# A change to a kernel

A Trainium2 kernel in raw Bass. Each change is traced through the code before it is run; then its result is given, and at the end why.

## The inputs

From the reference program:

~~~python
D_MODEL = 1024
BATCH = 1
SEQ = 256
DEPTH = 2
EPS = 1e-6
D_FF = -(-8 * D_MODEL // (3 * 256)) * 256
POOL_WINDOWS = (2, 4, 8, 16)
POOL_WIDTH = D_MODEL // 2
POOL_GROUP = POOL_WIDTH // len(POOL_WINDOWS)
HGRN_HEADS = 4
HGRN_DK = 128
HGRN_DV = (D_MODEL // 2) // HGRN_HEADS
HGRN_CHUNK = 64
HGRN_KW = HGRN_HEADS * HGRN_DK
HGRN_VW = HGRN_HEADS * HGRN_DV
HYB_IN = POOL_WIDTH + 2 * HGRN_KW + 2 * HGRN_VW
HYB_OUT = POOL_WIDTH + HGRN_VW
DIL_GROUPS = ((128, 1), (512, 4), (2048, 16))
ATT_HEADS_PER_GROUP = 8
ATT_HEAD_DIM = 64
ATT_GROUP_WIDTH = ATT_HEADS_PER_GROUP * ATT_HEAD_DIM
N_ATT_HEADS = len(DIL_GROUPS) * ATT_HEADS_PER_GROUP
ATT_QKV = 3 * len(DIL_GROUPS) * ATT_GROUP_WIDTH
ATT_OUT = ATT_GROUP_WIDTH
REL_BUCKETS = 32
REL_MAX_DIST = 2048
N_HYB = (DEPTH + 1) // 2
N_ATT = DEPTH // 2
HEAD_DIM = 128
BLOCK = 128
GRID_W = 64
NEG_INF = -1e30
RET_HEADS = D_MODEL // 256
RET_DK = 128
RET_DV = 256
RET_CHUNK = 128
RET_THETA = 10000.0
SWA_KV_HEADS = 2
def setup_inputs(seed=0):
    out = dict(first_inputs(seed))
    for name, value in second_inputs(seed + 1).items():
        if name != "x":
            out[name + "_2"] = value
    return out
def setup_inputs(seed=0):
    import zlib
    import numpy as np
    out = dict(_drawn_inputs(seed))
    spreads = {}
    factors = {'ret_norm_2': 4.264,
     'swa_q_norm_2': 8.0,
     'swa_k_norm_2': 8.0,
     'swa_sink_2': 8.0,
     'ax_q_norm_2': 8.0,
     'ax_k_norm_2': 8.0}
    for name, (base, spread) in spreads.items():
        noise = np.random.default_rng([zlib.crc32(name.encode()), seed]).standard_normal(out[name].shape)
        drawn = base * np.exp(spread * noise) if base else spread * noise
        out[name] = __import__('jax').numpy.asarray(drawn.astype(out[name].dtype))
    for name, factor in factors.items():
        out[name] = (out[name] * factor).astype(out[name].dtype)
    return out
~~~

## The kernel

This version passes the check below. Parts that the changes do not touch are left out, as marked.

~~~python
from contextlib import ExitStack
import concourse.bass as bass
from concourse import mybir
F32 = mybir.dt.float32
F32R = mybir.dt.float32r
ALU = mybir.AluOpType
ACT = mybir.ActivationFunctionType
AX = mybir.AxisListType.X
P = 128
S = 256
D = 1024
KD = D // P
# ... lines 13 to 18 left out
RAW = 6
HALF = 1024
# ... lines 21 to 23 left out
DG, DH, DE = 3, 8, 64
DIL_SCALE = DE ** -0.5
HEAD_SCALE = P ** -0.5
VLEN_DIL, VLEN_SWA = 384, 512
PHASES = [("hyb_in", 10), ("hyb_out", 4), ("ffn0", 3 * NG1), ("qkv", 18), ("att_out", 2), ("ffn1", 3 * NG1),
          ("even_in", 18), ("even_out", 8), ("mlp0", 2 * NG2), ("odd_in", 6), ("odd_out", 4), ("mlp1", 2 * NG2)]
FIRST, _n = {}, 0
ADA_FIRST = 8
EARLY = 3
for _name, _k in PHASES:
    FIRST[_name] = _n
# ... lines 35 to 62 left out
def program(nc, t):
    with ExitStack() as ctx:
        s = {name: ctx.enter_context(nc.semaphore(name)) for name in SEMS}
        raw_in = [s[f"raw_in{i}"] for i in range(RAW)]
# ... lines 67 to 70 left out
        ps = ctx.enter_context(nc.psum_tensor("ps", [P, 8, 512], F32))
        raw = sb(ctx, "raw", [P, RAW, 2 * HALF])
# ... lines 73 to 77 left out
        hhi, hlo = hboth[:, 0, :, :], hboth[:, 1, :, :]
        sb(ctx, "skew_end", [P, 32])
        cols = sb(ctx, "cols", [P, NCOLS])
        ident = sb(ctx, "ident", [P, P])
        ones = sb(ctx, "ones", [P, P])
        scol = sb(ctx, "scol", [P, 8, KD])
        shcol = sb(ctx, "shcol", [P, 8, KD])
        sc = sb(ctx, "sc", [P, KD])
        stat = sb(ctx, "stat", [P, 16])
        small = sb(ctx, "small", [P, 6, 16])
        diag = sb(ctx, "diag", [P, P])
        with ExitStack() as first:
            ada_ring = sb(first, "ada_ring", [P, 2, 4, 512])
            acc_a = sb(first, "acc_a", [P, 6 * 512])
            gg = sb(first, "gg", [P, 2, D])
            grow = sb(first, "grow", [P, D])
            with ExitStack() as r:
                xn1 = sb(r, "xn1", [P, 2, D])
                h321 = sb(r, "h321", [P, 2, 512])
                vtab = sb(r, "vtab", [33, 24 + 8])
                voh = sb(r, "voh", [33, 3 * VLEN_DIL + VLEN_SWA])
                vrow = sb(r, "vrow", [8, 3 * VLEN_DIL + VLEN_SWA])
# ... lines 100 to 106 left out
            with ExitStack() as r:
                f1 = sb(r, "f1", [P, 12, S])
                tok1 = sb(r, "tok1", [P, 2, 1024])
# ... lines 110 to 155 left out
        def flat(bank, n=2):
            return ps[:, bank:bank + n, :].rearrange("p a b -> p (a b)")
        def col(name, i=0, n=1):
            return cols[:, COLS[name] + i:COLS[name] + i + n]
# ... lines 160 to 190 left out
        def turned_ps(j, k):
            banks = TURN_BANKS[j]
            second = banks[k] in banks[:k]
            return ps[:, banks[k], second * S:(second + 1) * S]
        def bank_last(j, k):
            return max(i for i in range(KD) if TURN_BANKS[j][i] == TURN_BANKS[j][k])
        def h32_slot(j, k):
            return xn_of(j)[1][:, (k // 2) % 2, (k % 2) * S:(k % 2 + 1) * S]
        def splits_after(j, k):
            if j == 0:
                return [(k + 1) // 2] if k in (1, 3, 5) else []
            at = (3, 7) if j % 2 == 0 else (7, 7)
            return [next_halves(j)[i] for i in range(2) if at[i] == k]
        def next_halves(j):
            H0 = Y_DONE[j - 1]
            return H0 + 2, H0 + 3
        UP_BANK = (0, 2, 0)
        def parts_of(bank):
            return ps[:, bank:bank + 2, :].rearrange("p f (h t i) -> p f i t h", h=2, i=2)
# ... lines 210 to 219 stand in the diff
        def dl_tile1(hd):
            return flat(3 + 3 * hd)[:, 0:768]
        def dl_tile0(hd):
            return ps[:, 5, P:512] if hd else flat(3, 3)[:, 768:1152]
# ... lines 224 to 231 left out
        def hgrn_level(lv):
            m = 2 ** lv // 2
            bufs = [(bandqk[:, 0:1024], bandqk[:, 1024:2048]),
                    (pooled[:, :, :].rearrange("p a b -> p (a b)"), sq1[:, :, :].rearrange("p a b -> p (a b)"))]
            cur, nxt = [[a.rearrange("p (b two m) -> p b two m", two=2, m=m) for a in bufs[(lv + i + 1) % 2]]
                        for i in range(2)]
# ... lines 238 to 244 stand in the diff
        def hgrn_factors(lv):
            if lv % 2 or lv == 0:
                return bandqk[:, 0:1024], bandqk[:, 1024:2048]
            return pooled[:, :, :].rearrange("p a b -> p (a b)"), sq1[:, :, :].rearrange("p a b -> p (a b)")
        def src_cols(w, col0, kh):
            return w[kh * 512:(kh + 1) * 512, bass.ds(col0, 512)].rearrange("(k p) n -> p k n", p=P), 4
# ... lines 251 to 256 left out
        HYB = [("A", 0, 0), ("B", 1024, 4), ("B", 512, 0), ("A", 1536, 512), ("B", 2048, 8)]
        QKV_B = [("B", 0, 0), ("B", 512, 4), ("B", 1024, 8)]
        QKV_A = [("A", 3072, 0), ("A", 3584, 512), ("A", 4096, 1024)]
        EVEN = [("M", 4096, (24, 1024)), ("B", 3072, 16), ("B", 3584, 20), ("A", 1024, 0), ("A", 1536, 512),
                ("B", 0, 0), ("B", 512, 4), ("B", 2048, 8), ("B", 2560, 12)]
        ODD_Q = [("B", 0, 0), ("B", 512, 4)]
        ODD_K, ODD_V = 1024, 1280
# ... lines 264 to 279 stand in the diff
                for b, (_, col0, _) in enumerate(blocks):
                    for kh in range(2):
                        load(n + 2 * b + kh, it, src_cols(w, col0 + step * it, kh))
            def swiglu(n, layer):
                wi, wo = ffn_in[layer], ffn_out[layer]
                load(n, 0, src_up(wi, 0))
                load(n + 1, 0, src_up(wi, FF))
                with sp.Fori(0, (NG1 - 1) // 2) as i:
# ... lines 288 to 292 left out
            def mlp(n, layer, iters):
                wi, wo = up2[layer], down2[layer]
                load(n, 0, src_up(wi, 0))
                with sp.Fori(0, iters) as i:
                    for j in range(3):
                        load(n + 1 + 2 * j, i, src_up(wi, (3 * i + j + 1) * GW))
                        load(n + 2 + 2 * j, i, src_down(wo, (3 * i + j) * GW))
                for g in range(3 * iters, NG2):
# ... lines 301 to 311 stand in the diff
            swiglu(FIRST["ffn0"], 0)
            with sp.Fori(0, 2) as i:
                proj(FIRST["qkv"], t["att_w_qkv"][0], QKV_B, i, 1536)
            proj(FIRST["qkv"] + 12, t["att_w_qkv"][0], QKV_A)
            for c in range(2):
                load(FIRST["att_out"] + c, 0, src_down(t["att_w_out"][0], c * 2 * P))
# ... lines 318 to 328 left out
            for i in range(4):
                tt, c = i // 2, slice((i % 2) * 512, (i % 2 + 1) * 512)
                sp.wait_ge(s["x_ready"], 4 * 7 + i + 1)
                sp.dma_start(t["out"][0, tt * P:(tt + 1) * P, c], x[:, tt, c]).then_inc(s["out_done"], 16)
            sp.wait_ge(s["out_done"], 64)
        @block.gpsimd
        def _(pool):
# ... lines 336 to 360 left out
            pool.wait_ge(s["ada_used"], ADA_FIRST)
# ... lines 362 to 375 left out
            pool.wait_ge(s["hlo_ready"], 8 * 3)
# ... lines 377 to 380 left out
                src = bass.AP(t["vec_dil"].tensor, t["vec_dil"].offset + h * VLEN_DIL,
                              [[1, P], [DH * VLEN_DIL, DG], [1, S]])
                pool.dma_start(dbias[:, h % 2, :, :], src).then_inc(DL_BIAS[h % 2], 16)
            pool.wait_ge(s["hlo_ready"], 8 * 5)
# ... lines 385 to 398 left out
        def _(act):
            A = nc.scalar
            def split(H, it=0):
                if isinstance(it, int) and H >= HALVES:
                    return
                n, h = H // 2, H % 2
                if h == 0:
                    act.wait_ge(raw_in[slot(n)], in_count(n) + 16 * it)
                if H >= 4:
                    act.wait_ge(s["pe_used"], H - 3 + 12 * it)
                A.copy(whi[:, H % 4, :], raw[:, slot(n), h * HALF:(h + 1) * HALF]).then_inc(s["hi_ready"], 1)
            def evac(b, done, kind, dst, f, tok, it=0, per=0):
                act.wait_ge(s["pe_used"], done + 12 * it)
                pair = pair_of(b)
                if kind == "B":
                    out = f[:, bass.ds(dst + per * it, 4), :].rearrange("p a (i t) -> p a i t", i=2)
                    A.copy(out, unpaired(flat(pair), 4)).then_inc(s["proj_free"], 1)
                elif kind == "A":
                    A.copy(tok[:, :, dst:dst + 512].rearrange("p a (i t) -> p a i t", i=2),
                           unpaired(flat(pair), 2)).then_inc(s["proj_free"], 1)
                else:
                    A.copy(f[:, dst[0]:dst[0] + 2, :].rearrange("p a (i t) -> p a i t", i=2),
                           unpaired(ps[:, pair, :], 2))
                    A.copy(tok[:, :, dst[1]:dst[1] + 256].rearrange("p a (i t) -> p a i t", i=2),
                           unpaired(ps[:, pair + 1, :], 2)) \
                        .then_inc(s["proj_free"], 1)
            def proj(name, blocks, f, tok, at=0, it=0, per=0, last=None):
                for b, (kind, _, dst) in enumerate(blocks):
                    for q in range(4):
                        if b == last and q == 3:
                            evac(BLOCK0[name] + at + b, 2 * FIRST[name] + 4 * (at + b + 1), kind, dst, f, tok, it, per)
                        split(2 * (FIRST[name] + 2 * (at + b)) + 4 + q, it)
                    if b != last:
                        evac(BLOCK0[name] + at + b, 2 * FIRST[name] + 4 * (at + b + 1), kind, dst, f, tok, it, per)
# ... lines 433 to 435 left out
            def rsqrt(dst, src, scale, sem_ln, n_ln, sem_r):
                A.activation(dst, src, ACT.Ln, bias=eps[:, 0:1], scale=scale).then_inc(sem_ln, 1)
                act.wait_ge(sem_ln, n_ln)
                A.activation(dst, dst, ACT.Exp, scale=-0.5).then_inc(sem_r, 1)
# ... lines 440 to 449 left out
            def square_x(j, i):
                c = slice((i % 2) * 512, (i % 2 + 1) * 512)
                act.wait_ge(s["x_ready"], 4 * (j - 1) + i + 1) if j else act.wait_ge(s["x_in"], 16)
                A.activation(xn_of(j)[0][:, i // 2, c], x[:, i // 2, c], ACT.Square,
                             accum_out=stat[:, 4 + i:5 + i]).then_inc(s["ssq_x"], 1)
            def root(dst, half, total, sem_mean, n, sem_root):
                act.wait_ge(s[sem_mean], n)
                small_n[0] += 1
                A.activation(dst, half, ACT.Ln, bias=total, scale=1.0 / D).then_inc(s["act_step"], 1)
                act.wait_ge(s["act_step"], small_n[0])
                A.activation(dst, dst, ACT.Exp, scale=-0.5).then_inc(s[sem_root], 1)
# ... lines 461 to 464 left out
            def root_x(j, tt):
                act.wait_ge(s["ssq_x"], 4 * j + 2 * tt + 2)
                root(small[:, 5, 3 + tt:4 + tt], stat[:, 5 + 2 * tt:6 + 2 * tt], small[:, 5, 7 + tt:8 + tt],
                     "mean_x", 2 * j + tt + 1, "root_x")
            def norms(j):
                if j in (1, 2, 3, 4):
                    square_y(j - 1, 0)
                    square_y(j - 1, 1)
                    root_y(j - 1, 0)
                    square_y(j - 1, 2)
                    if j != 3:
                        square_x(j, 0)
                    square_y(j - 1, 3)
                    root_y(j - 1, 1)
                    if j == 3:
                        square_x(j, 0)
                else:
                    square_x(j, 0)
                square_x(j, 1)
                root_x(j, 0)
                square_x(j, 2)
                square_x(j, 3)
# ... lines 487 to 493 stand in the diff
                        A.copy(hhi[:, k, :], h32_slot(j, k)).then_inc(s["hhi_ready"], 1)
                    elif j < 4:
                        act.wait_ge(s["turned"], 8 * j + bank_last(j, k) + 1)
                        if k >= 4:
                            act.wait_ge(s["hlo_ready"], 8 * j + k - 3)
                        A.activation(h32_slot(j, k), turned_ps(j, k), ACT.Identity, bias=shcol[:, j, k:k + 1],
                                     scale=scol[:, j, k:k + 1])
                        A.activation(hhi[:, k, :], turned_ps(j, k), ACT.Identity, bias=shcol[:, j, k:k + 1],
                                     scale=scol[:, j, k:k + 1]).then_inc(s["hhi_ready"], 1)
                    else:
                        act.wait_ge(s["turned"], 8 * j + bank_last(j, k) + 1)
                        A.activation(hhi[:, k, :], turned_ps(j, k), ACT.Copy,
                                     scale=scol[:, j, k:k + 1]).then_inc(s["hhi_ready"], 1)
                    for H in splits_after(j, k):
                        split(H)
            def swiglu(n, call):
                H0, G = 2 * n, NG1 * call
                def body(g, it=0, before=range(2), after=range(2, 6)):
# ... lines 512 to 521 left out
                    A.copy(hidhi1[:, g % 2, :], hid1[:, g % 2, :]).then_inc(s["hhid_hi"], 1)
# ... lines 523 to 535 left out
            def swiglu_summed(n):
# ... lines 537 to 540 left out
                def high(g, it=0):
# ... lines 542 to 544 left out
                    A.copy(hidhi1[:, g % 2, :], hid1[:, g % 2, :]).then_inc(s["hhid_hi"], 1)
# ... lines 546 to 596 left out
            act.dma_start(ident[:, :], t["ident"]).then_inc(s["const_in"], 16)
            act.dma_start(vtab[:, :], t["vtab"]).then_inc(s["const_in"], 16)
            act.dma_start(voh[:, :], t["voh"]).then_inc(s["const_in"], 16)
            act.wait_ge(s["cols_in"], 16)
# ... lines 601 to 625 stand in the diff
            act.dma_start(masks[:, :, :], t["masks"]).then_inc(s["band_in"], 16)
            act.dma_start(bandqk[:, :], t["band"]).then_inc(s["band_in"], 16)
# ... lines 628 to 634 stand in the diff
                                 scale=-1.0).then_inc(s["sig_ready"], 1)
                    act.wait_ge(s["sig_ready"], 1)
                    A.activation(fl[:, 1024:2048], fl[:, 1024:2048], ACT.Sigmoid).then_inc(s["sig_ready"], 1)
                    tables(SILU)
                    act.wait_ge(s["pool_d"], 1)
                    A.copy(pooled[:, :, :].rearrange("p a b -> p (a b)"), flat(6)).then_inc(s["pool_dc"], 1)
                    act.wait_ge(s["lb_done"], 1)
                    act.wait_ge(s["sig_ready"], 2)
                    for h in range(HL):
                        a = h * S
                        A.activation(bandqk[:, 1024 + a:1024 + a + S], sq1[:, h, :], ACT.Copy,
                                     scale=small[:, 4, 4 + h:5 + h])
                        ins = A.activation(fl[:, 1024 + a:1024 + a + S], fl[:, 1024 + a:1024 + a + S], ACT.Identity,
                                           bias=small[:, 4, h:h + 1], scale=small[:, 4, 4 + h:5 + h])
                    ins.then_inc(s["hg_prep"], 1)
# ... lines 650 to 652 left out
            for g in range(4):
                A.activation(y1[:, g, :], ps[:, 6 + g // 2, (g % 2) * S:(g % 2 + 1) * S], ACT.Copy,
                             scale=col("pool_scale", g)).then_inc(s["pool_yc"], 1)
            def level_copies(lv):
# ... lines 657 to 663 left out
                A.copy(kn[:, :, 1, :], k4[:, :, 1, :]).then_inc(s["hg_copied"], 1)
            def merge_blocks(lv):
# ... lines 666 to 669 left out
                for i in range(P // (2 * m)):
                    r, c = slice(2 * m * i, 2 * m * i + m), slice(2 * m * i + m, 2 * m * (i + 1))
                    ins = A.copy(att1[r, :, c], scores[r, :, c])
                ins.then_inc(s["hg_merged"], 1)
# ... lines 674 to 688 left out
            A.copy(att1o[:, :, :].rearrange("p a b -> p (a b)"), ps[:, 2, :]).then_inc(s["hg_merged"], 1)
# ... lines 690 to 717 left out
            def dl_exp(p, hd, tt):
                a, n, k = (0, 768, 4 * p + 2 * hd) if tt else (768, 384, 4 * p + 2 * hd + 1)
                act.wait_ge(s["dl_z"], k + 1)
                A.activation(prob2[:, p % 2, hd, a:a + n], prob2[:, p % 2, hd, a:a + n], ACT.Exp, scale=-1.0,
                             bias=small[:, 0, k:k + 1], accum_out=small[:, 1, k:k + 1]).then_inc(s["dl_e"], 1)
# ... lines 723 to 779 left out
            def sw_exp(h):
# ... lines 781 to 785 left out
                A.activation(small[:, 3, 2 * h:2 * h + 2], small[:, 0, 2 * h:2 * h + 2], ACT.Exp,
                             bias=sinkt[:, h:h + 1]).then_inc(s["sw_sink"], 1)
# ... lines 788 to 949 left out
            def ax_exp(h):
# ... lines 951 to 953 left out
                for u in range(2):
                    A.activation(prob3[:, h % 3, u * S:(u + 1) * S], ps[:, h % 2, u * S:(u + 1) * S], ACT.Exp,
                                 bias=small[:, 0, 2 * h + u:2 * h + u + 1],
# ... lines 957 to 1008 left out
            A.activation(rs3[:, 0, :], rs3[:, 0, :], ACT.Exp, scale=-0.5).then_inc(s["ax_r"], 1)
# ... lines 1010 to 1035 left out
        def _(dve):
            V = nc.vector
            steps = [0]
            def link(ins):
                steps[0] += 1
                ins.then_inc(s["dve_step"], 1)
                dve.wait_ge(s["dve_step"], steps[0])
            def split(H, it=0):
                if isinstance(it, int) and H >= HALVES:
                    return
                n, h = H // 2, H % 2
                dve.wait_ge(s["hi_ready"], H + 1 + 12 * it)
                V.tensor_tensor(wlo[:, H % 4, :], raw[:, slot(n), h * HALF:(h + 1) * HALF],
                                whi[:, H % 4, :].bitcast(F32), ALU.subtract).then_inc(s["lo_ready"], 1)
            def ada_item(acc, b, n, k, it=0, bias=None):
                kh, kk = k // 4, k % 4
# ... lines 1052 to 1054 left out
                if k == 0 and bias is not None:
                    dve.wait_ge(s[f"wrow_in{bias}"], 16)
                    ins = V.scalar_tensor_tensor(out=out, in0=ada_ring[:, kh, kk, :], scalar=sc[:, k:k + 1],
                                                 in1=gg[:, bias, n:n + 512], op0=ALU.mult, op1=ALU.add)
                elif k == 0:
                    ins = V.tensor_scalar(out, ada_ring[:, kh, kk, :], sc[:, k:k + 1], None, ALU.mult)
                else:
                    dve.wait_ge(s["ada_step"], 8 * b + k + 16 * it)
                    ins = V.scalar_tensor_tensor(out=out, in0=ada_ring[:, kh, kk, :], scalar=sc[:, k:k + 1],
                                                 in1=out, op0=ALU.mult, op1=ALU.add)
                ins.then_inc(s["ada_step"], 1)
# ... lines 1066 to 1076 stand in the diff
                    else:
                        ins = V.scalar_tensor_tensor(out=out, in0=w, scalar=sc[:, k:k + 1], in1=out, op0=ALU.mult,
# ... lines 1079 to 1086 stand in the diff
            def mod_cols(j, bank):
                dve.wait_ge(s["cols_sum"], 4 + j)
                V.tensor_tensor(shcol[:, j, :], ps[:, bank, 0:8], col("b_shift", 8 * j, 8), ALU.add)
                link(V.tensor_tensor(scol[:, j, :], ps[:, bank, 8:16], col("b_scale", 8 * j, 8), ALU.add))
# ... lines 1091 to 1097 stand in the diff
                V.tensor_tensor(gg[:, j % 2, :], flat(bank), gg[:, j % 2, :], ALU.add).then_inc(s["gate_added"], 1)
            def gate_gain(j):
                dve.wait_ge(s["gate_added"], j - 1)
                dve.wait_ge(s["grow_in"], 16 * (j + 1))
                V.tensor_tensor(gg[:, j % 2, :], gg[:, j % 2, :], grow[:, :], ALU.mult).then_inc(s["gates_ready"], 1)
            def mod_gate(j, bank):
                gate_add(j, bank)
                gate_gain(j)
            def whole_gate(j, bank):
                dve.wait_ge(s["gates_sum"], j + 1)
                dve.wait_ge(s["grow_in"], 16 * (j + 1))
                V.tensor_tensor(gg[:, j, :], flat(bank), grow[:, :], ALU.mult).then_inc(s["gates_ready"], 1)
# ... lines 1110 to 1112 left out
            def mean_y(p, tt):
                dve.wait_ge(s["ssq_y"], 4 * p + 2 * tt + 1)
                V.tensor_scalar(small[:, 5, 5 + tt:6 + tt], stat[:, 2 * tt:2 * tt + 1], 1.0 / D, EPS, ALU.mult,
                                ALU.add).then_inc(s["mean_y"], 1)
            def mean_x(j, tt):
                dve.wait_ge(s["ssq_x"], 4 * j + 2 * tt + 1)
                V.tensor_scalar(small[:, 5, 7 + tt:8 + tt], stat[:, 4 + 2 * tt:5 + 2 * tt], 1.0 / D, EPS, ALU.mult,
                                ALU.add).then_inc(s["mean_x"], 1)
# ... lines 1121 to 1127 left out
            def update_x(p, i):
# ... lines 1129 to 1131 left out
                V.scalar_tensor_tensor(out=x[:, tt, cols_of(i)], in0=xn_of(p)[1][:, i % 2, :],
                                       scalar=r_y[:, tt:tt + 1], in1=x[:, tt, cols_of(i)], op0=ALU.mult,
                                       op1=ALU.add).then_inc(s["x_ready"], 1)
# ... lines 1135 to 1139 left out
            def scaled_x(j):
                dve.wait_ge(s["root_x"], 2 * j + 1)
                V.tensor_scalar(xn_of(j)[0][:, 0, :], x[:, 0, :], r_x[:, 0:1], None, ALU.mult) \
                    .then_inc(s["xn_ready"], 1)
            def scaled_diag(j):
                dve.wait_ge(s["root_x"], 2 * j + 2)
                V.tensor_scalar(diag[:, :], ident[:, :], r_x[:, 1:2], None, ALU.mult).then_inc(s["diag_ready"], 1)
# ... lines 1147 to 1172 left out
            def pre(j):
                def shifted(k):
                    dve.wait_ge(s["turned"], 8 * j + bank_last(j, k) + 1)
                    if k >= 4:
                        dve.wait_ge(s["hlo_ready"], 8 * j + k - 3)
                    V.tensor_scalar(h32_slot(j, k), turned_ps(j, k), scol[:, j, k:k + 1], shcol[:, j, k:k + 1],
                                    ALU.mult, ALU.add).then_inc(s["h32_ready"], 1)
                if j < 4:
                    shifted(1)
                for k in range(KD):
                    lo = hlo[:, k, :]
                    hi = hhi[:, k, :].bitcast(F32)
                    if j < 4:
                        dve.wait_ge(s["hhi_ready"], 8 * j + k + 1)
                        V.tensor_tensor(lo, h32_slot(j, k), hi, ALU.subtract).then_inc(s["hlo_ready"], 1)
                        if k % 2 == 0 and k + 3 < KD:
                            shifted(k + 3)
                    else:
                        dve.wait_ge(s["hhi_ready"], 8 * j + bank_last(j, k) + 1)
                        V.scalar_tensor_tensor(out=lo, in0=turned_ps(j, k), scalar=scol[:, j, k:k + 1], in1=hi,
                                               op0=ALU.mult, op1=ALU.subtract).then_inc(s["hlo_ready"], 1)
                    for H in splits_after(j, k):
                        split(H)
            def proj(name, blocks, at=0, it=0):
                for b in range(len(blocks)):
                    for q in range(4):
                        split(2 * (FIRST[name] + 2 * (at + b)) + 4 + q, it)
# ... lines 1200 to 1240 left out
            def swiglu_summed(n):
                H0, G = 2 * n, NG1
                def gate_sum(g, it=0):
                    dve.wait_ge(s["pe_used"], H0 + 2 if isinstance(it, int) and g == 0 else H0 + 6 * g + 12 * it)
                    V.tensor_reduce(in_order(tmp1[:, g % 2, :], 2), parts_of(0), AX, ALU.add).then_inc(s["gate_sum"], 1)
                def value_sum(g, it=0):
                    dve.wait_ge(s["pe_used"], H0 + 4 if isinstance(it, int) and g == 0 else H0 + 6 * g + 2 + 12 * it)
                    V.tensor_reduce(in_order(hid1[:, g % 2, :], 2), parts_of(2), AX, ALU.add).then_inc(s["val_sum"], 1)
# ... lines 1249 to 1253 left out
                def low(g, it=0):
                    dve.wait_ge(s["hhid_hi"], G + g + 1 + 2 * it)
                    V.tensor_tensor(hidlo1[:, g % 2, :], hid1[:, g % 2, :], hidhi1[:, g % 2, :].bitcast(F32),
                                    ALU.subtract).then_inc(s["hhid_lo"], 1)
# ... lines 1258 to 1286 left out
            def mlp(n, call, iters):
# ... lines 1288 to 1292 left out
                def body(g, it=0, splits=range(4)):
                    dve.wait_ge(s["mhid_hi"], G + g + 1 + 3 * it)
                    V.tensor_tensor(hidlo2[:, g % 3, :], hid2[:, g % 3, :], hidhi2[:, g % 3, :].bitcast(F32),
                                    ALU.subtract).then_inc(s["mhid_lo"], 1)
# ... lines 1297 to 1315 left out
            V.memset(ones[:, :], 1.0)
            V.memset(shcol[:, :, :], 0.0)
            V.memset(small[:, 5, :], EPS).then_inc(s["one_ready"], 1)
            dve.wait_ge(s["cols_in"], 16)
            dve.wait_ge(s["one_ready"], 1)
            V.tensor_copy(scol[:, 4:8, :].rearrange("p a b -> p (a b)"), col("g_two", 0, 32))
            link(V.tensor_scalar(col("ax_q"), col("ax_q"), HEAD_SCALE, None, ALU.mult))
# ... lines 1323 to 1337 stand in the diff
            link(V.tensor_tensor(lbt[:, 4:8], stat[:, 12:16], lbt[:, 0:4], ALU.mult))
            link(V.tensor_tensor(lbt[:, 0:4], lbt[:, 4:8], lbt[:, 4:8], ALU.subtract))
            link(V.tensor_scalar(lbt[:, 0:4], lbt[:, 0:4], 0.0, None, ALU.max))
# ... lines 1341 to 1347 stand in the diff
            for q in range(4):
                split(2 * (FIRST["hyb_in"] + 4) + 4 + q)
                if q == 1:
                    ada_part(acc_a, 2, 512 * 2, 0)
# ... lines 1352 to 1364 left out
            def level(lv):
# ... lines 1366 to 1377 left out
                V.tensor_tensor(tot[1][:, 0:nb], t3[:, :, 0], t3[:, :, 1], ALU.mult).then_inc(s["hg_step"], 1)
# ... lines 1379 to 1405 left out
            for c in range(2):
                dve.wait_ge(s["hyb_hi"], c + 2)
                V.tensor_tensor(hlo[:, 4 + 2 * c:6 + 2 * c, :], y1[:, 4 + 2 * c:6 + 2 * c, :],
                                hhi[:, 4 + 2 * c:6 + 2 * c, :].bitcast(F32), ALU.subtract).then_inc(s["hyb_lo"], 1)
# ... lines 1410 to 1428 left out
            def dl_scores(p, hd):
# ... lines 1430 to 1434 left out
                for tt, a, n in ((1, 0, 768), (0, 768, 384)):
# ... lines 1436 to 1440 left out
                    V.tensor_tensor_reduce(out=out.rearrange("p (g s) -> p g s", g=DG), in0=src, in1=win,
                                           scale=-DIL_SCALE, scalar=3.0e38, op0=ALU.add, op1=ALU.min,
# ... lines 1443 to 1513 left out
            def sw_divide(h):
# ... lines 1515 to 1519 left out
                for u in range(2):
                    p = prob3[:, h % 3, u * S:(u + 1) * S]
                    ins = V.tensor_scalar(p, p, small[:, 4, 2 * h + u:2 * h + u + 1], None, ALU.mult)
# ... lines 1523 to 1706 left out
            def ax_divide(h):
                dve.wait_ge(s["ax_e"], 2 * h + 2)
                link(V.reciprocal(small[:, 4, 2 * h:2 * h + 2], small[:, 1, 2 * h:2 * h + 2]))
                for u in range(2):
                    p = prob3[:, h % 3, u * S:(u + 1) * S]
                    ins = V.tensor_scalar(p, p, small[:, 4, 2 * h + u:2 * h + u + 1], None, ALU.mult)
# ... lines 1713 to 1778 left out
        def _(pe):
            def mm(out, lhsT, rhs, first=True, last=True):
                return pe.matmul(out, lhsT, rhs, start=first, stop=last, skip_group_check=True)
# ... lines 1782 to 1792 left out
            def half(H, it, k):
# ... lines 1794 to 1797 left out
            def proj(name, blocks, at=0, it=0, j=None):
                for i, (kind, _, _) in enumerate(blocks):
                    b = BLOCK0[name] + at + i
                    pair = pair_of(b)
                    H0 = 2 * (FIRST[name] + 2 * (at + i))
                    if b >= 3:
                        pe.wait_ge(s["proj_free"], free_for(b) + 3 * it)
                    for h in range(4):
                        proj_half(kind, pair, H0 + h, h, it, j if i == 0 else None)
            def proj_half(kind, pair, H, h, it=0, j=None, parts=(0, 1)):
                wh, wl = half(H, it, 2)
                for kk in parts:
                    k = 2 * h + kk
                    if j is not None:
                        turned_in(j, k)
                    first, last = k == 0, k == KD - 1
                    if kind in "BM":
                        for ft in range(4 if kind == "B" else 2):
                            c = slice(ft * P, (ft + 1) * P)
                            m = three(ps[:, pair + ft // 2, (ft % 2) * S:(ft % 2 + 1) * S],
                                      wh[:, kk, c], wl[:, kk, c], paired(hhi[:, k, :]), paired(hlo[:, k, :]),
                                      first and ft % 2 == 0, last and ft % 2 == 1)
                    if kind in "AM":
                        for tt in range(2):
                            ts = slice(tt * P, (tt + 1) * P)
                            c = slice(0, 512) if kind == "A" else slice(256, 512)
                            out = ps[:, pair + tt, :] if kind == "A" else \
                                ps[:, pair + 1, tt * S:(tt + 1) * S]
                            m = three(out, hhi[:, k, ts], hlo[:, k, ts], paired(wh[:, kk, c]), paired(wl[:, kk, c]),
                                      first and (kind == "A" or tt == 0), last and (kind == "A" or tt == 1))
                if parts[-1] == 1:
                    m.then_inc(s["pe_used"], 1)
# ... lines 1830 to 1896 left out
            def turn(j, warm=0):
                xn, _ = xn_of(j)
                keep_warm(warm, {1: 1, 2: 5, 3: 1, 4: 0}.get(j, 3))
                pe.wait_ge(s["xn_ready"], j + 1)
                for k in range(KD):
                    pe.transpose(turned_ps(j, k)[:, 0:P], xn[:, 0, k * P:(k + 1) * P], ident[:, :])
                pe.wait_ge(s["diag_ready"], j + 1)
                turn_second(j, range(4 if j >= 4 else KD))
            def turn_second(j, parts):
                for k in parts:
                    mm(turned_ps(j, k)[:, P:S], x[:, 1, k * P:(k + 1) * P], diag[:, :]).then_inc(s["turned"], 1)
# ... lines 1908 to 1969 left out
                    for g in range(3):
                        body(g, i)
                for g in range(3 * iters, NG2):
                    body(g)
# ... lines 1974 to 2015 stand in the diff
                for i in range(2):
                    m = mm(ps[:, 6 + g // 2, (g % 2) * S:(g % 2 + 1) * S], tok1[:, i, g * P:(g + 1) * P],
                           bandqk[:, (i * 4 + g) * S:(i * 4 + g + 1) * S], i == 0, i == 1)
            m.then_inc(s["pool_d"], 1)
            proj("hyb_in", HYB[2:3], 2)
            qs = f1[:, 0:4, :].rearrange("p a b -> p (a b)")
            def level_scores(lv):
                QG, KR = hgrn_factors(lv)
                bank = hgrn_bank(lv)
# ... lines 2025 to 2086 left out
            for i in range(16):
                m = mm(ps[:, 0, i:i + P], acc_a[:, 1024 + i * P:1024 + (i + 1) * P], ones[:, :])
                for k in PE_LAST if i >= 12 else ():
                    m = mm(ps[:, 0, i:i + P], ada_ring[:, 1, k - 4, (i - 12) * P:(i - 11) * P],
                           sc[:, k:k + 1].to_broadcast([P, P]), False, True)
            m.then_inc(s["ada_step"], len(PE_LAST))
            mm(ps[:, 1, 0:P], ident[:, :], ident[:, :]).then_inc(s["cols_sum"], 1)
            turn(1)
            swiglu(FIRST["ffn0"], 0, 1)
            pe.wait_ge(s["gates_ready"], 2)
# ... lines 2097 to 2103 stand in the diff
            proj("qkv", QKV_A[0:2], 6)
            pe.wait_ge(s["ada_step"], 8 * 20)
            pe.wait_ge(s["proj_free"], 12)
            sum_gates(acc_a, 4 * 512, 3)
# ... lines 2108 to 2506 left out
def constants():
# ... lines 2508 to 2520 left out
    voh = np.zeros((33, 3 * VLEN_DIL + VLEN_SWA), f)
    voh[32] = NEG
# ... lines 2523 to 2560 left out
def layout(v):
# ... lines 2562 to 2566 left out
    parts = {
# ... lines 2568 to 2575 left out
    vtab = np.concatenate([tables, np.ones((1, 32), tables.dtype)], 0)
    return {"cols": np.ascontiguousarray(cols), "vtab": np.ascontiguousarray(vtab)}
DIRECT = ["x", "ada_w", "ada_b", "norm_post", "ffn_w_in", "ffn_w_out", "hyb_w_in", "hyb_w_out", "pool_w", "att_w_qkv",
          "att_w_out", "w_in_even_2", "w_out_even_2", "ret_decay_logit_2", "swa_sink_2", "w_in_odd_2", "w_out_odd_2",
          "w_mlp_up_2", "w_mlp_down_2"]
def kernel(**inputs):
# ... lines 2582 to 2592 left out
    t["vec_dil"] = nc.dram_tensor("vec_dil", (DG, DH, VLEN_DIL), F32).ap()
# ... lines 2594 to 2597 left out
~~~

## The check

Each version is built for the chip and then run in the instruction-level simulator with its race detector on. The run must end, and the outputs must be finite and agree with the reference within bounds. A version can fail by a data race, a semaphore race, a deadlock, NaN or inf, wrong values, a read of memory that it has not written, or a refusal by the build. The simulator fills memory that was never written with NaN and refuses most reads of bytes that still belong to an earlier tile. The race detector takes semaphore waits and drains, with what follows from them, as order. Queue order serves between TensorE's matmuls and transposes, except in the row-tile case below; on another engine it does not order a compute instruction's write after an earlier compute instruction's read, whatever the distance. It also counts as data races, when nothing orders them, two engines on one PSUM bank and 32-partition quadrant, reads included; two matmuls from different row tiles of one tiling mode into one bank and quadrant; and two Pool instructions in which different Q7 cores both read or both write the same 16 partitions, the cores being counted from each operand's start partition. A wait on an engine's compute instruction covers its earlier compute instructions. Most reads of SBUF or PSUM bytes last written under another tensor's name are refused, padding included.

## Change 1, to the kernel above

~~~diff
--- before.py
+++ after.py
@@ -210,10 +210,14 @@
         SPLITS = {NG2 - 2: range(2), NG2 - 1: range(-2, 0)}
         def xn_of(j):
             return (xn1, h321) if j < 4 else (xn2, h322)
+        def ring(n):
+            return n + 4 if 0 <= n < 2 else n + ADA_FIRST
+        def ada_ring_at(a):
+            return a if a < 4 else a + 2
         def slot(n):
-            return (n + ADA_FIRST) % RAW
+            return ring(n) % RAW
         def in_count(n):
-            return 16 * ((n + ADA_FIRST) // RAW + 1)
+            return 16 * (ring(n) // RAW + 1)
         ada_flat = ada_ring[:, :, :, :].rearrange("p a b c -> p (a b c)")
         pt2, yd = ada_flat[:, 0:20 * P], ada_flat[:, 20 * P:20 * P + S]
         DL_BIAS = [s["dl_bias0"], s["dl_bias1"]]
@@ -238,7 +242,8 @@
             return cur, nxt, 1024 // (2 * m)
         def hgrn_bank(lv):
             return 0 if lv == NM - 1 else 4 + 2 * (lv % 2)
-        DIRECT = {6: (3,), 7: (2, 3)}
+        ADA_COLUMNS = (0, 1024, 512, 1536)
+        DIRECT = {3: (2, 3), 4: (3,), 5: (3,), 6: (3,), 7: (2, 3)}
         DVE_LAST, PE_LAST = (4, 5), (6, 7)
         def ada_direct(a):
             return DIRECT.get(a, ())
@@ -264,16 +269,26 @@
         block = ctx.enter_context(nc.Block())
         @block.sync
         def _(sp):
+            def after_ada(a):
+                sp.wait_ge(s["ada_used"], a + 1)
+                if a in DIRECT:
+                    sp.wait_ge(s["ada_pe"], sorted(DIRECT).index(a) + 1)
+            def load_ada(a):
+                if a >= 4:
+                    after_ada(a - 4)
+                ap, k = src_cols(t["ada_w"][0, 0], ADA_COLUMNS[a // 2], a % 2)
+                at = ada_ring_at(a) % RAW
+                sp.dma_start(raw[:, at, :].rearrange("p (k n) -> p k n", k=k), ap).then_inc(raw_in[at], 16)
             def load(n, it, src):
                 ap, k = src
                 if isinstance(it, int) and EARLY <= n < FIRST["ffn0"]:
                     sp.wait_ge(s["lo_ready"], 2 * (n - EARLY) + 2)
-                if n >= RAW:
+                if n >= RAW + 2:
                     sp.wait_ge(s["lo_ready"], 2 * (n - RAW) + 2 + 12 * it)
-                elif n + ADA_FIRST >= RAW:
-                    sp.wait_ge(s["ada_used"], n + ADA_FIRST - RAW + 1)
-                    if n + ADA_FIRST - RAW in DIRECT:
-                        sp.wait_ge(s["ada_pe"], n + ADA_FIRST - RAW - 5)
+                elif n >= 4:
+                    after_ada(n)
+                elif n >= 2:
+                    sp.wait_ge(s["lo_ready"], 2 * (n - 2) + 2)
                 dst = raw[:, slot(n), :].rearrange("p (k n) -> p k n", k=k)
                 sp.dma_start(dst, ap).then_inc(raw_in[slot(n)], 16)
             def proj(n, w, blocks, it=0, step=0):
@@ -301,11 +316,17 @@
                     if g + 1 < NG2:
                         load(n + 1 + 2 * g, 0, src_up(wi, (g + 1) * GW))
                     load(n + min(2 + 2 * g, 2 * NG2 - 1), 0, src_down(wo, g * GW))
-            for a in range(ADA_FIRST):
-                load(a - ADA_FIRST, 0, src_cols(t["ada_w"][0, 0], (a // 2) * 512, a % 2))
-                if a == 3:
-                    sp.dma_start(x[:, :, :], t["x"][0].rearrange("(t p) n -> p t n", p=P)).then_inc(s["x_in"], 16)
-            proj(FIRST["hyb_in"], t["hyb_w_in"][0], HYB)
+            load_ada(0)
+            sp.dma_start(x[:, :, :], t["x"][0].rearrange("(t p) n -> p t n", p=P)).then_inc(s["x_in"], 16)
+            for a in range(1, 4):
+                load_ada(a)
+            for n in range(2):
+                load(n, 0, src_cols(t["hyb_w_in"][0], HYB[n][1], 0))
+            for a in range(4, ADA_FIRST):
+                load_ada(a)
+            for n in range(2, 4):
+                load(n, 0, src_cols(t["hyb_w_in"][0], HYB[n - 2][1], 1))
+            proj(FIRST["hyb_in"] + 4, t["hyb_w_in"][0], HYB[2:])
             for c in range(4):
                 load(FIRST["hyb_out"] + c, 0, src_down(t["hyb_w_out"][0], c * 2 * P))
             sp.wait_ge(ada_in[1], 16 * 5)
@@ -487,7 +508,7 @@
                 root_x(j, 1)
             def pre(j):
                 if j < 4:
-                    act.wait_ge(s["mod_ready"], j + 1)
+                    act.wait_ge(s["mod_ready"], j + 2)
                 for k in range(KD):
                     if j < 4 and k % 2:
                         act.wait_ge(s["h32_ready"], 4 * j + k // 2 + 1)
@@ -601,25 +622,38 @@
             A.activation(sc[:, :], col("c", 0, 8), ACT.Silu).then_inc(s["sil_c"], 1)
             tables(LN_EXP)
             act.wait_ge(s["one_ready"], 1)
+            norms(0)
+            act.wait_ge(s["vec_dil"], 1)
+            A.copy(vrow[:, 3 * VLEN_DIL:], ps[0:8, 7, :]).then_inc(s["vec_dil_c"], 1)
+            act.wait_ge(s["root_x"], 2)
+            act.wait_ge(s["ssq_x"], 4)
+            A.activation(xn1[:, 0, :], x[:, 0, :], ACT.Copy, scale=small[:, 5, 3:4]).then_inc(s["xn_ready"], 1)
+            A.activation(xn1[:, 1, :], x[:, 1, :], ACT.Copy, scale=small[:, 5, 4:5]).then_inc(s["diag_ready"], 1)
             for g in range(3):
-                act.wait_ge(s["vec_dil"], g + 1)
-                A.activation(vrow[:, g * VLEN_DIL:(g + 1) * VLEN_DIL], ps[0:8, 4 + g, 0:VLEN_DIL], ACT.Copy,
+                act.wait_ge(s["vec_dil"], g + 2)
+                A.activation(vrow[:, g * VLEN_DIL:(g + 1) * VLEN_DIL], ps[0:8, 1 + g, 0:VLEN_DIL], ACT.Copy,
                              scale=1.0 / DIL_SCALE).then_inc(s["vec_dil_c"], 1)
-            act.wait_ge(s["vec_dil"], 4)
-            A.copy(vrow[:, 3 * VLEN_DIL:], ps[0:8, 7, :]).then_inc(s["vec_dil_c"], 1)
             act.wait_ge(s["vec_dil_c"], 4)
             act.dma_start(t["vec_dil"].rearrange("g h n -> h g n"),
                           vrow[:, 0:3 * VLEN_DIL].rearrange("h (g n) -> h g n", g=3)).then_inc(s["vec_out"], 16)
             act.dma_start(t["vec_swa"], vrow[:, 3 * VLEN_DIL:]).then_inc(s["vec_out"], 16)
-            norms(0)
-            act.wait_ge(s["root_x"], 1)
-            act.wait_ge(s["ssq_x"], 2)
-            A.activation(xn1[:, 0, :], x[:, 0, :], ACT.Copy, scale=small[:, 5, 3:4]).then_inc(s["xn_ready"], 1)
-            act.wait_ge(s["const_in"], 48)
-            act.wait_ge(s["root_x"], 2)
-            A.activation(diag[:, :], ident[:, :], ACT.Copy, scale=small[:, 5, 4:5]).then_inc(s["diag_ready"], 1)
-            split(0)
-            pre(0)
+            def first_pre(parts):
+                for k in parts:
+                    if k >= 4:
+                        act.wait_ge(s["hlo_ready"], k - 3)
+                    A.activation(h32_slot(0, k), turned_ps(0, k), ACT.Identity, bias=shcol[:, 0, k:k + 1],
+                                 scale=scol[:, 0, k:k + 1])
+                    A.activation(hhi[:, k, :], turned_ps(0, k), ACT.Identity, bias=shcol[:, 0, k:k + 1],
+                                 scale=scol[:, 0, k:k + 1]).then_inc(s["hhi_ready"], 1)
+            act.wait_ge(s["turned"], 8)
+            for half in range(2):
+                split(4 * half)
+                act.wait_ge(s["mod_ready"], half + 1)
+                first_pre((4 * half, 4 * half + 1))
+                split(4 * half + 1)
+                first_pre((4 * half + 2, 4 * half + 3))
+                split(4 * half + 2)
+                split(4 * half + 3)
             act.wait_ge(s["lb_step"], 1)
             A.activation(stat[:, 12:16], stat[:, 8:12], ACT.Exp).then_inc(s["lb_act"], 1)
             act.wait_ge(s["vec_out"], 32)
@@ -628,7 +662,16 @@
             act.dma_start(poolw[:, :, :], t["pool_w"][0].rearrange("g c d -> c g d")).then_inc(s["band_in"], 16)
             fl = f1[:, :, :].rearrange("p a b -> p (a b)")
             for b in range(3):
-                proj("hyb_in", HYB[b:b + 1], f1, tok1, b)
+                if b == 0:
+                    split(8)
+                    split(9)
+                    evac(0, 6, "A", HYB[0][2], f1, tok1)
+                elif b == 1:
+                    split(10)
+                    split(11)
+                    evac(1, 8, "B", HYB[1][2], f1, tok1)
+                else:
+                    proj("hyb_in", HYB[b:b + 1], f1, tok1, b)
                 if b == 1:
                     act.wait_ge(s["proj_free"], 2)
                     A.activation(sq1[:, :, :].rearrange("p a b -> p (a b)"), fl[:, 1024:2048], ACT.Sigmoid,
@@ -1066,11 +1109,12 @@
             def ada_part(acc, b, n, kh, it=0, bias=None):
                 for kk in range(4):
                     ada_item(acc, b, n, 4 * kh + kk, it, bias)
-            def ada_first(a):
-                dve.wait_ge(raw_in[a % RAW], 16 * (a // RAW + 1))
+            def ada_first(a, parts=range(4)):
+                at = ada_ring_at(a)
+                dve.wait_ge(raw_in[at % RAW], 16 * (at // RAW + 1))
                 mine = [kk for kk in range(4) if kk not in ada_direct(a)]
-                for kk in mine:
-                    k, w = 4 * (a % 2) + kk, raw[:, a % RAW, kk * 512:(kk + 1) * 512]
+                for kk in [kk for kk in mine if kk in parts]:
+                    k, w = 4 * (a % 2) + kk, raw[:, at % RAW, kk * 512:(kk + 1) * 512]
                     out = acc_a[:, (a // 2) * 512:(a // 2 + 1) * 512]
                     if k == 0:
                         ins = V.tensor_scalar(out, w, sc[:, k:k + 1], None, ALU.mult)
@@ -1079,8 +1123,9 @@
                                                      op1=ALU.add)
                     if kk != mine[-1]:
                         link(ins)
-                ins.then_inc(s["ada_used"], 1)
-                dve.wait_ge(s["ada_used"], a + 1)
+                    else:
+                        ins.then_inc(s["ada_used"], 1)
+                        dve.wait_ge(s["ada_used"], a + 1)
             def ada_block(acc, b, n, bias=None):
                 for kh in range(2):
                     ada_part(acc, b, n, kh, 0, bias)
@@ -1091,7 +1136,19 @@
                 V.scalar_tensor_tensor(out=scol[:, j, :], in0=scol[:, j, :], scalar=1.0,
                                        in1=col("g_pre", 8 * j, 8), op0=ALU.add, op1=ALU.mult) \
                     .then_inc(s["mod_ready"], 1)
-                dve.wait_ge(s["mod_ready"], j + 1)
+                dve.wait_ge(s["mod_ready"], j + 2)
+            def first_mod(half):
+                k, bank = 4 * half, 4 * half
+                dve.wait_ge(s["cols_sum"], 2 * half + 2)
+                V.tensor_tensor(shcol[:, 0, k:k + 4], ps[:, bank, 0:4], col("b_shift", k, 4), ALU.add)
+                link(V.tensor_tensor(scol[:, 0, k:k + 4], ps[:, bank, 4:8], col("b_scale", k, 4), ALU.add))
+                V.scalar_tensor_tensor(out=scol[:, 0, k:k + 4], in0=scol[:, 0, k:k + 4], scalar=1.0,
+                                       in1=col("g_pre", k, 4), op0=ALU.add, op1=ALU.mult) \
+                    .then_inc(s["mod_ready"], 1)
+            def first_low(k):
+                dve.wait_ge(s["hhi_ready"], k + 1)
+                V.tensor_tensor(hlo[:, k, :], h32_slot(0, k), hhi[:, k, :].bitcast(F32), ALU.subtract) \
+                    .then_inc(s["hlo_ready"], 1)
             def gate_add(j, bank):
                 dve.wait_ge(s["gates_sum"], j + 1)
                 dve.wait_ge(s[f"wrow_in{j % 2}"], 16 * (j // 2 + 1))
@@ -1323,15 +1380,33 @@
             link(V.tensor_scalar(col("swa_q"), col("swa_q"), HEAD_SCALE, None, ALU.mult))
             V.tensor_tensor(stat[:, 8:12], col("lb", 0, 4), col("lb", 0, 4), ALU.subtract).then_inc(s["lb_step"], 1)
             dve.wait_ge(s["sil_c"], 1)
-            for a in range(4):
-                ada_first(a)
+            ada_first(0)
             mean_x(0, 0)
             mean_x(0, 1)
-            for a in range(4, ADA_FIRST):
+            for a in range(1, 4):
                 ada_first(a)
-            mod_cols(0, 0)
+            first_mod(0)
             split(0)
-            pre(0)
+            first_low(0)
+            first_low(1)
+            split(1)
+            first_low(2)
+            ada_first(4, (0,))
+            first_low(3)
+            split(2)
+            ada_first(4, (1, 2))
+            split(3)
+            for a in range(5, ADA_FIRST):
+                ada_first(a)
+            first_mod(1)
+            split(4)
+            first_low(4)
+            first_low(5)
+            split(5)
+            first_low(6)
+            first_low(7)
+            split(6)
+            split(7)
             lbt = small[:, 4, :]
             dve.wait_ge(s["lb_act"], 1)
             link(V.reciprocal(lbt[:, 0:4], stat[:, 12:16]))
@@ -1341,7 +1416,6 @@
             V.tensor_scalar(lbt[:, 4:8], lbt[:, 0:4], -1.0, 1.0, ALU.mult, ALU.add).then_inc(s["lb_done"], 1)
             QG = bandqk[:, 0:1024]
             fl = f1[:, :, :].rearrange("p a b -> p (a b)")
-            proj("hyb_in", HYB[0:1], 0)
             ada_block(acc_a, 0, 0, 0)
             proj("hyb_in", HYB[1:2], 1)
             ada_block(acc_a, 1, 512, 0)
@@ -1974,42 +2048,51 @@
             def add_cols(nb):
                 pe.wait_ge(s["ada_used"], 2 * nb + 2)
                 for i in range(4 * nb, 4 * nb + 4):
-                    m = mm(ps[:, 0, i:i + 1], acc_a[:, i * P:(i + 1) * P], ones[:, 0:1], i == 0, True)
+                    m = mm(ps[:, 4 * (nb // 2), i % 8:i % 8 + 1], acc_a[:, i * P:(i + 1) * P], ones[:, 0:1],
+                           i == 0, True)
                 m.then_inc(s["cols_sum"], 1)
             def warm_ones(n):
                 for _ in range(n):
                     mm(ps[:, 1, 0:P], ones[:, :], ones[:, :])
             def ada_cols(a):
-                pe.wait_ge(raw_in[a % RAW], 16 * (a // RAW + 1))
+                at = ada_ring_at(a)
+                pe.wait_ge(raw_in[at % RAW], 16 * (at // RAW + 1))
                 for kk in ada_direct(a):
                     k = 4 * (a % 2) + kk
                     for i in range(4):
-                        c = 4 * (a // 2) + i
-                        m = mm(ps[:, 0, c:c + 1], raw[:, a % RAW, kk * 512 + i * P:kk * 512 + (i + 1) * P],
-                               sc[:, k:k + 1], False, False)
+                        c = 4 * (a // 2 % 2) + i
+                        m = mm(ps[:, 4 * (a // 4), c:c + 1], raw[:, at % RAW, kk * 512 + i * P:kk * 512 + (i + 1) * P],
+                               sc[:, k:k + 1], a == 4 and i == 0, False)
                 m.then_inc(s["ada_pe"], 1)
             pe.wait_ge(s["one_ready"], 1)
             warm_ones(12)
             pe.wait_ge(s["const_in"], 48)
+            mm(ps[0:8, 7, :], vtab[:, 24:32], voh[:, 3 * VLEN_DIL:]).then_inc(s["vec_dil"], 1)
             for g in range(DG):
-                mm(ps[0:8, 4 + g, 0:VLEN_DIL], vtab[:, 8 * g:8 * g + 8], voh[:, g * VLEN_DIL:(g + 1) * VLEN_DIL]) \
+                mm(ps[0:8, 1 + g, 0:VLEN_DIL], vtab[:, 8 * g:8 * g + 8], voh[:, g * VLEN_DIL:(g + 1) * VLEN_DIL]) \
                     .then_inc(s["vec_dil"], 1)
-            mm(ps[0:8, 7, :], vtab[:, 24:32], voh[:, 3 * VLEN_DIL:]).then_inc(s["vec_dil"], 1)
-            warm_ones(30)
             add_cols(0)
+            pe.wait_ge(s["vec_dil_c"], 1)
+            pe.wait_ge(s["xn_ready"], 1)
+            for k in range(KD):
+                pe.transpose(turned_ps(0, k)[:, 0:P], xn1[:, 0, k * P:(k + 1) * P], ident[:, :])
+            pe.wait_ge(s["diag_ready"], 1)
+            for k in range(KD):
+                pe.transpose(turned_ps(0, k)[:, P:S], xn1[:, 1, k * P:(k + 1) * P], ident[:, :]) \
+                    .then_inc(s["turned"], 1)
+            ada_cols(3)
             add_cols(1)
-            warm_ones(4)
             pe.wait_ge(s["vec_dil_c"], 4)
-            turn(0)
-            ada_cols(6)
-            warm_ones(4)
-            add_cols(2)
-            warm_ones(2)
-            ada_cols(7)
-            warm_ones(2)
-            add_cols(3)
             warm_ones(8)
-            proj("hyb_in", HYB[0:2], j=0)
+            for q in range(8):
+                b = q // 2 % 2
+                proj_half(HYB[b][0], 2 * b, q, 2 * (q // 4) + q % 2, 0, None if b else 0)
+                if 1 <= q <= 3:
+                    ada_cols(q + 3)
+                if q == 3:
+                    add_cols(2)
+                    ada_cols(7)
+                    add_cols(3)
             pe.wait_ge(s["proj_free"], 1)
             pe.wait_ge(s["band_in"], 48)
             for g in range(4):
@@ -2097,7 +2180,7 @@
             sum_cols(acc_a, 0, 3)
             sum_gate(acc_a, 4 * 512, 2, 0)
             turn(2, 0)
-            pe.wait_ge(s["mod_ready"], 3)
+            pe.wait_ge(s["mod_ready"], 4)
             sum_gate(acc_a, 4 * 512, 2, 1)
             with pe.Fori(0, 2) as i:
                 proj("qkv", QKV_B, 0, i, j=2)
~~~

### Trace

1. Hunks, in the diff's order.
- `ring`, `ada_ring_at`, `slot`, `in_count`: new placement in the six `raw` slots.
- `ADA_COLUMNS` and `DIRECT`: block order becomes 0, 1024, 512, 1536, and five items have PE-side parts.
- SP: `after_ada`, `load_ada`, new waits in `load`, new load order.
- ACT `pre`: `mod_ready` threshold goes to `j + 2`.
- ACT start: `norms(0)` moves earlier, the vec rows move to banks 1..3 and 7, `xn1[:, 1, :]` replaces `diag`, and `split(0)` plus `pre(0)` become `first_pre`.
- ACT blocks 0 and 1: splits and evacs are written out.
- DVE: `ada_first` takes parts; `first_mod` and `first_low` are new; `mod_cols` threshold moves; `pre(0)` and `proj(HYB[0:1])` go.
- PE: column sums in banks 0 and 4, transposes inline, interleaved `proj_half`, and a later `mod_ready` wait of 4.

2. Slots. `ada_ring_at` gives 0..3, then 6..9, so slots 0..3 twice. `ring(0)=4`, `ring(1)=5`, `ring(2)=10`, `ring(3)=11`, `ring(4)=12`. Slot 0 holds ada 0 (16), ada 4 (32) and n=4, whose `in_count` is 16*(12//6+1)=48. Slot 4 holds n=0 (16), n=2 (32) and n=8 (ring 16, 48). The counts match.

3. Is a slot refilled too early? n=2 waits `lo_ready` 2 and n=3 waits 4, which are the two halves of n=0 and of n=1. n=4..7 go through `after_ada(n)`, covering ada 4..7. n=8 waits 2*(8-6)+2=6, so n=2 is split. In `after_ada`, the sorted `DIRECT` is 3..7, so `ada_pe` must reach 1..5; PE issues `ada_cols` 3, 4, 5, 6, 7 in that order. Closed by `sorted(DIRECT).index(a) + 1`.

4. Column layout. Blocks 0 and 1 are shift and scale for k 0..3; blocks 2 and 3 are the same for k 4..7. `add_cols` puts i=0..7 in bank 0 and i=8..15 in bank 4, columns `i % 8`. `first_mod` reads `0:4` and `4:8` of bank `4 * half`. For a=3, c runs 4..7 in bank 0; for a=4, 0..3 in bank 4. Bank 0's bits are cleared by `i == 0`, and bank 4's by `a == 4 and i == 0`, each the first column write there. The Trainium skill says a matmul without `first_mm` then overwrites where the bit is clear and adds where it is set, so the sums come out.

5. Can bank 4 still hold transposed data when `ada_cols(4)` writes? `TURN_BANKS` and `turned_in` are left out. `ada_cols(4)` comes after q=1, whose halves need hhi and hlo for k 0..3. ACT reads k 4..7 only after `mod_ready` 2, which follows `cols_sum` 4. The printed lines show no conflict here.

6. Start-up on ACT. `norms(0)` squares into `xn1`; the copies then wait `root_x` 2 and `ssq_x` 4, which covers the overwrite. `vec_dil` 1 is the bank 7 matmul, now issued first, and g waits `g + 2`. `diag_ready` still gets one increment for j=0. The `const_in` wait left ACT; PE keeps its own before reading `ident` and `vtab`.

7. First projection. q=0,1 is block 0 with halves 0,1; q=2,3 is block 1 with halves 2,3; q=4,5 finishes block 0 (`pe_used` 6) and q=6,7 block 1 (8). `evac(0, 6, ...)` and `evac(1, 8, ...)` agree. ACT `split(4)` waits `pe_used` 1. ACT then waits `mod_ready` 2, which needs `add_cols(3)` on PE after q=3, and that needs only splits 0..3. There is no cycle in this stretch.

8. `ada_first(4, (0,))` then `(1, 2)`: mine is 0, 1, 2, so `ada_used` rises only at kk=2. The PE reads of raw kk=3 touch other bytes and no writer. In `first_pre`, k>=4 waits `hlo_ready` k-3, so `h32_slot` is not overwritten before its subtraction.

9. Counters of the removed `pre(0)`. On DVE, each `pre(j)` for j<4 ran `shifted(1)`, then `shifted(3)`, `shifted(5)`, `shifted(7)`: four increments of `h32_ready`. It also gave eight `hlo_ready`, and ACT's `pre` gave eight `hhi_ready`. The replacements: `first_pre` increments `hhi_ready` for k 0..7 (8), `first_low` increments `hlo_ready` for k 0..7 (8), `mod_ready` gets 2, compensated by `j + 2`. `h32_ready` is incremented by neither: `first_pre` writes both `h32_slot` and `hhi` on ACT and increments only `hhi_ready`.

10. Is the later threshold lowered to match? The diff's own context keeps `act.wait_ge(s["h32_ready"], 4 * j + k // 2 + 1)`, and DVE `pre` is untouched. Run j=1, with `h32_ready` at 0:
- DVE `shifted(1)` brings it to 1.
- ACT does k=0, and `hhi_ready` becomes 9.
- DVE waits 8+0+1=9, writes hlo 0, then runs `shifted(3)`: `h32_ready` is 2.
- ACT at k=1 waits 4*1+0+1=5.
- DVE at k=1 waits `hhi_ready` 10, which only that ACT copy would give.

Neither moves. Even the whole of DVE `pre(1)` would bring the count only to 4, below 5.

11. Could an unseen line supply the four missing counts? In the earlier version `pre(0)` consumed 1..4 and `pre(1)` 5..8, exactly four per call, so the printed counting is self-contained. The diff adds no `h32_ready` increment. PE's `turn(1)` and `swiglu(FIRST["ffn0"], 0, 1)` show that the j=1 stage exists and needs hhi and hlo; the calls of `pre(1)` themselves are in left-out lines.

12. Remaining place: `mod_ready` for j=2 is 4 on PE, equal to two plus one for j=1 plus one for j=2. That agrees.

13. Ranking. The slots, the PSUM sums and the early order hold on the printed lines, with bank 4 the least visible. The missing `h32_ready` increments stop ACT at j=1, k=1 on every schedule, and DVE, PE and SP follow. The forecast is a deadlock at the second pre-norm.

Verdict before the run: it deadlocks (chance of passing: 4 in 100).

### Result

The version deadlocked.

~~~text
DeadlockException: Deadlock detected!
simulate(): machine quiescent with 46 timeline(s) still parked — deadlock:
  core 0 I-1019: parked on SemWait { wait: SyncWait { sync_type: semaphore, id: 140, ant_name: Some("h32_ready"), wait_mode: sem_ge_imm, wait_value: Some(5), wait_reg: None }, receive_overhead_ns: 8 }
  core 0 I-11711: parked on SemWait { wait: SyncWait { sync_type: semaphore, id: 125, ant_name: Some("lo_ready"), wait_mode: sem_ge_reg, wait_value: None, wait_reg: Some("SP_tmp_167") }, receive_overhead_ns: 0 }
  core 0 I-3186: parked on SemWait { wait: SyncWait { sync_type: semaphore, id: 141, ant_name: Some("hhi_ready"), wait_mode: sem_ge_imm, wait_value: Some(10), wait_reg: None }, receive_overhead_ns: 7 }
  core 0 I-5757: parked on SemWait { wait: SyncWait { sync_type: semaphore, id: 142, ant_name: Some("hlo_ready"), wait_mode: sem_ge_imm, wait_value: Some(10), wait_reg: None }, receive_overhead_ns: 29 }
[cut]
~~~

## Trying a fix

Step 10 found this fault. `h32_ready` parked at 5 is ACT at j=1, k=1; `hhi_ready` parked at 10 is DVE waiting for that copy; `hlo_ready` parked at 10 likely belongs to PE's `turned_in`. The threshold must drop by the four counts that `pre(0)` supplied.

~~~diff
--- before.py
+++ after.py
@@ -512,5 +512,5 @@
                 for k in range(KD):
                     if j < 4 and k % 2:
-                        act.wait_ge(s["h32_ready"], 4 * j + k // 2 + 1)
+                        act.wait_ge(s["h32_ready"], 4 * (j - 1) + k // 2 + 1)
                         A.copy(hhi[:, k, :], h32_slot(j, k)).then_inc(s["hhi_ready"], 1)
                     elif j < 4:
~~~

With `pre(0)` gone, j=1 waits for 1 to 4, j=2 for 5 to 8 and j=3 for 9 to 12, which are the increments of `shifted` in those calls. Each wait again names the write of its own slot, so the order is as before the change. The other counts keep eight per call. A fault in later code, or a race or wrong sum that the deadlock hid, is the remaining risk, chiefly around banks 1 and 4, whose turn layout is not printed. Chance of passing: 84 in 100.

The patched version passed the check.

The run confirms that lowering the kept threshold ends the deadlock and that it hid no second fault in the simulator; the patched version was not run on a chip. It cures the fault and gives up nothing of the change. "The threshold must drop" is too strong: four `h32_ready` increments in `first_pre` could serve too, though no run tested that. "The other counts keep eight per call" is false of `mod_ready`: two at the start, then one per call.

## Why change 1 failed

The rule, from the code, is that a `wait_ge` threshold must be reachable from the increments issued. Before the change, every `pre(j)` with `j < 4`, the first included, raised the semaphore four times, so the factor `4 * j` was exact. The Trainium skill's page "Debugging Trainium Hangs" names unsatisfiable semaphore waits as a hang cause, so a chip would hang too (not run).

The trace in hindsight. Steps 9 and 10 decided it, and they hold.

One slip: step 7's "that needs only splits 0..3" is false. `add_cols(3)` also waits `ada_used` 2*3+2 = 8, and q = 0, 1 consume the hhi and hlo of k 0..3, as step 5 says. Its conclusion of no cycle there still holds.

Step 5 left `TURN_BANKS` and `turned_in` unresolved because they are left out; step 11 could not see the calls of `pre(1)`, which the parked waits now confirm. The patched version keeps the new start-up and bank use, which settles those doubts for the simulator.

To carry over. When a special-cased first call replaces a shared routine, count the increments of every semaphore the routine raised. Where the new first call gives a different number, adjust the later absolute thresholds or supply the missing increments. This change adjusted them for `mod_ready` but did neither for `h32_ready`.
